# A change to a kernel

A Trainium2 kernel in Tile for eight cores. Each change is traced through the code before it is run; then its result is given, and at the end why.

## The inputs

From the reference program:

~~~python
D_MODEL = 2048
BATCH = 1
SEQ = 512
DEPTH = 1
CTX_LEN = 256
GRID_W = 64
D_MIX = D_MODEL
D_FOURIER = D_MIX // 4
N_FGROUPS = 4
FG_DIM = D_FOURIER // N_FGROUPS
D_SSD = D_MIX - D_FOURIER
SSD_HEAD_DIM = 64
SSD_HEADS = D_SSD // SSD_HEAD_DIM
SSD_GROUPS = 4
HEADS_PER_GROUP = SSD_HEADS // SSD_GROUPS
D_STATE = 128
D_CONV = 5
CONV_DIM = D_SSD + 2 * SSD_GROUPS * D_STATE
CHUNK = 128
D_IN_PROJ = D_FOURIER + D_SSD + CONV_DIM + 2 * SSD_HEADS
D_FF = 4 * D_MODEL
EPS = 1e-6
kernel_name = 'hybrid_fnet_ssd_dit_trunk'
_drawn_inputs = setup_float32
def setup_float32(seed: int = 0) -> dict:
    key = jax.random.key(0)
    ks = jax.random.split(key, 24)
    f32 = jnp.float32
    nrm = lambda k, shape, s: jax.random.normal(k, shape, f32) * s
    u_dt = jax.random.uniform(ks[12], (DEPTH, 2, SSD_HEADS), f32)
    dt0 = jnp.exp(u_dt * (np.log(0.1) - np.log(0.001)) + np.log(0.001)).astype(f32)
    dt_bias = dt0 + jnp.log(-jnp.expm1(-dt0))
    return {
        'x': nrm(ks[0], (BATCH, SEQ, D_MODEL), 1.0),
        'c': nrm(ks[1], (BATCH, D_MODEL), 1.0),
        'ctx': nrm(ks[2], (BATCH, CTX_LEN, D_MODEL), 1.0),
        'c_ctx': nrm(ks[3], (D_MODEL,), 1.0),
        'w_ada': nrm(ks[4], (DEPTH, D_MODEL, 6 * D_MODEL), 0.5 * D_MODEL ** -0.5),
        'b_ada': nrm(ks[5], (DEPTH, 6 * D_MODEL), 0.02),
        'g_mix': 1.0 + nrm(ks[6], (DEPTH, D_MODEL), 0.02),
        'w_in': nrm(ks[7], (DEPTH, D_MODEL, D_IN_PROJ), D_MODEL ** -0.5),
        'conv_w': nrm(ks[8], (DEPTH, D_CONV, CONV_DIM), D_CONV ** -0.5),
        'conv_b': nrm(ks[9], (DEPTH, CONV_DIM), 0.02),
        'dt_bias': dt_bias,
        'a_log': jnp.log(jax.random.uniform(ks[10], (DEPTH, 2, SSD_HEADS), f32, 1.0, 16.0)),
        'd_skip': 1.0 + nrm(ks[11], (DEPTH, SSD_HEADS), 0.1),
        'g_ssd_norm': 1.0 + nrm(ks[13], (DEPTH, D_SSD), 0.02),
        'w_fourier': nrm(ks[14], (DEPTH, N_FGROUPS, FG_DIM, FG_DIM), FG_DIM ** -0.5),
        'w_out': nrm(ks[15], (DEPTH, D_MIX, D_MODEL), D_MIX ** -0.5),
        'g_mlp': 1.0 + nrm(ks[16], (DEPTH, D_MODEL), 0.02),
        'w_mlp1': nrm(ks[17], (DEPTH, D_MODEL, D_FF), D_MODEL ** -0.5),
        'w_mlp2': nrm(ks[18], (DEPTH, D_FF, D_MODEL), D_FF ** -0.5),
        'g_final': 1.0 + nrm(ks[19], (D_MODEL,), 0.02),
    }
def setup_float32(seed=0):
    import zlib
    import numpy as np
    out = dict(_drawn_inputs(seed))
    spreads = {}
    factors = {'ctx': 5.314,
     'c_ctx': 5.732,
     'g_mix': 7.429,
     'conv_b': 7.465,
     'd_skip': 35.752,
     'g_ssd_norm': 23.375,
     'g_mlp': 6.397,
     'g_final': 8.479}
    for name, (base, spread) in spreads.items():
        noise = np.random.default_rng([zlib.crc32(name.encode()), seed]).standard_normal(out[name].shape)
        drawn = base * np.exp(spread * noise) if base else spread * noise
        out[name] = __import__('jax').numpy.asarray(drawn.astype(out[name].dtype))
    for name, factor in factors.items():
        out[name] = (out[name] * factor).astype(out[name].dtype)
    return out
def setup_inputs():
    return {k: jnp.asarray(v).astype(jnp.bfloat16) for k, v in setup_float32(0).items()}
~~~

## The kernel

This version passes the check below. Parts that the changes do not touch are left out, as marked.

~~~python
import contextlib
import numpy as np
import ml_dtypes
import concourse.bass as bass
from concourse import mybir
from concourse.libnrt import PhysicalAddress, get_dma_mask_from_physical, logical_to_physical_core_id
from concourse.kernels.custom_comms.operand import DstId, remote_transfer
BF = mybir.dt.bfloat16
F32 = mybir.dt.float32
ACTF = mybir.ActivationFunctionType
ALU = mybir.AluOpType
AX = mybir.AxisListType
EPS = 1e-6
G8 = [list(range(8))]
G2 = [[2 * i, 2 * i + 1] for i in range(4)]
NE = 8
def input_shard_spec():
    return {}
def _tables():
    i = np.arange(128)
    t, c = i[:, None], i[None, :]
    cb = np.concatenate([(t == c), (t <= c), (t >= c), (t > c), (t < c), np.ones((128, 128))], 1).astype(np.float32)
# ... lines 23 to 38 left out
    def __init__(self, tc, eng):
        self.tc, self.eng = tc, eng
    def __getattr__(self, name):
        f = getattr(self.eng, name)
        return lambda *a, **k: self.tc.keep_in_program_order(f(*a, **k))
# ... lines 44 to 56 left out
def kernel(tc, ins, outs):
# ... lines 58 to 60 left out
    P = nc.gpsimd
    V, S, T = (_Pinned(tc, e) for e in (nc.vector, nc.scalar, nc.tensor))
# ... lines 63 to 73 left out
    with contextlib.ExitStack() as es:
        cst = es.enter_context(tc.sbuf_pool(name="cst", bufs=1))
        wk = es.enter_context(tc.sbuf_pool(name="wk", bufs=1))
# ... lines 77 to 81 left out
        def big(n="big"):
            return ps.tile([128, 512], F32, tag="big", bufs=6, name=n)
        def sml(n):
            return ps.tile([128, 512], F32, tag="trp", bufs=2, name=n)
        def trp(n="trp"):
            return ps.tile([128, 1024], BF, tag="trp", bufs=2, name=n)
        idt = cst.tile([128, 128], BF, name="idt")
        nc.scalar.dma_start(out=idt[:], in_=cb_d[:, 0:128])
        crow = cst.tile([32, 128], BF, name="crow")
# ... lines 91 to 93 left out
        cbt = cst.tile([128, 640], BF, name="cbt")
        upp, low = cbt[:, 0:128], cbt[:, 128:256]
        wmf, wmb, ones = cbt[:, 256:384], cbt[:, 384:512], cbt[:, 512:640]
        xt = xp.tile([96, 2048], BF, name="xt")
        sync.dma_start(out=xt[0:64, :], in_=x_[0, bds(pid * 64, 64), :])
        sync.dma_start(out=xt[64:96, :], in_=ctx_[0, bds(pid * 32, 32), :])
        def ada_load(a, b, after=None):
            r = []
            for h in range(2):
                t = ep.tile([128, 8, 512], BF, tag="ada", bufs=4, name="ada")
                if after is not None:
                    for o in (0, 256):
                        P.tensor_copy(t[0:1, 0, o:o + 1], after)
                ks = slice(h * 1024, (h + 1) * 1024)
                for o, ch in ((0, a), (256, b)):
                    sync.dma_start(out=t[:, :, o:o + 256],
                                   in_=wada[0, ks, bds(pid * 256 + ch * 2048, 256)].rearrange("(k p) c -> p k c", p=128))
                r.append(t)
            return r
        ada0 = ada_load(0, 1)
        gmix = cst.tile([16, 128], BF, name="gmix")
        nc.scalar.dma_start(out=gmix[:], in_=ins["g_mix"][0, :].rearrange("(k p) -> k p", p=128))
        bad = cst.tile([1, 6, 256], BF, name="bad")
        sync.dma_start(out=bad[:], in_=bada[0:1, :].rearrange("o (n c) -> o n c", n=6)[:, :, bds(pid * 256, 256)])
        one1 = cst.tile([1, 32], BF, name="one1")
        P.memset(one1[:], 1.0)
        prm = cst.tile([7, 320], BF, name="prm")
        P.memset(prm[:], 0.0)
        eps = cst.tile([128, 1], F32, name="eps")
        P.memset(eps[:], EPS)
        onef = cst.tile([128, 1], F32, name="onef")
        P.memset(onef[:], 1.0)
        geps = cst.tile([128, 1], F32, name="geps")
        P.memset(geps[:], 192 * EPS)
        nh = cst.tile([128, 1], F32, name="nh")
        P.memset(nh[:], -0.5)
        warm = cst.tile([128, 1], F32, name="warm")
        S.activation(warm[:], onef[:], ACTF.Silu)
        wi = ep.tile([128, 16, 768], BF, name="wi")
        P.memset(wi[:, :, 688:704], 0.0)
        identf = cst.tile([128, 128], F32, name="identf")
        V.tensor_copy(identf[:], ident)
        mf32 = cst.tile([128, 3, 128], F32, name="mf32")
        pt = trp()
        T.transpose(pt[:, 0:32], crow[:], ident[0:32, 0:32])
        csil = cst.tile([128, 2, 16], BF, name="csil")
# ... lines 140 to 142 left out
        gm = cst.tile([128, 16], F32, name="gm")
        V.tensor_copy(gm[:], pg[:, 0:16])
        junk = xp.tile([96, 2048], BF, name="junk")
        sq2 = xp.tile([96, 2], F32, name="sq2")
        S.activation(junk[:, 0:1024], xt[:, 0:1024], ACTF.Square, accum_out=sq2[:, 0:1])
        V.scalar_tensor_tensor(junk[:, 1024:2048], xt[:, 1024:2048], 1.0, xt[:, 1024:2048], ALU.mult, ALU.mult, accum_out=sq2[:, 1:2])
        ms = xp.tile([96, 1], F32, name="ms")
        V.tensor_tensor(ms[:], sq2[:, 0:1], sq2[:, 1:2], ALU.add)
        V.tensor_scalar(ms[:], ms[:], 1.0 / 2048, EPS, ALU.mult, ALU.add)
        rs = xp.tile([96, 1], F32, name="rs")
        P.tensor_tensor(rs[:], ms[:], nh[0:96, :], ALU.pow)
        xs = xp.tile([96, 2048], BF, name="xs")
        xsl = xp.tile([128, 16, 64], BF, name="xsl")
        xsc = cst.tile([128, 16, 32], BF, name="xsc")
        for h in range(2):
            V.tensor_scalar(xs[:, h * 1024:(h + 1) * 1024], xt[:, h * 1024:(h + 1) * 1024], rs[:], None, ALU.mult)
            pt = trp()
            for k in range(8):
# ... lines 161 to 163 left out
            if h == 0:
                S.copy(xsl[:, 0:8, :], pv[:, :, 0:64])
                S.copy(xsc[:, 0:8, :], pv[:, :, 64:96])
            else:
                V.tensor_copy(xsl[:, 8:16, :], pv[:, :, 0:64])
                V.tensor_copy(xsc[:, 8:16, :], pv[:, :, 64:96])
# ... lines 170 to 173 left out
        mrow = xp.tile([2, 512], F32, name="mrow")
# ... lines 175 to 178 left out
        for o in (640, 704):
            V.tensor_copy(wi[0:1, 0, o:o + 1], mrow[0:1, 0:1])
        def wi_load(dst, off, n):
            sync.dma_start(out=wi[:, :, dst:dst + n],
                           in_=win[0, :, bds(off, n)].rearrange("(k p) c -> p k c", p=128))
        sync.dma_start(out=wi[:, :, 640:688], in_=win[0, :, 4608:4656].rearrange("(k p) c -> p k c", p=128))
        wi_load(704, 4096 + pid * 64, 64)
        mall = xp.tile([16, 512], F32, name="mall")
        xl_ = [wk.tile([128, 8, 8, 64], BF, tag="yf", bufs=2, name=f"xal{h}") for h in range(2)]
        xc_ = ep.tile([128, 8, 16, 32], BF, tag="c8", bufs=1, name="xac")
        wrm = big("wrm")
        def keep_busy(n):
            for _ in range(n):
                T.matmul(wrm[:], lhsT=ident[0:96, :], rhs=xs[:, 0:512], start=True, stop=True)
        with tc.collective(replica_groups=G8, shared_outs=[mall[:], xl_[0][:], xl_[1][:], xc_[:]], sems=4) as cc:
            def half(h):
                return cc.remote_dma_broadcast_einops(xl_[h][:].rearrange("p r k c -> p r (k c)"), xsl[:, h * 8:(h + 1) * 8].rearrange("p k c -> p (k c)"), remote_sem=cc.sems[h], repeat="R p f -> S p R f")
# ... lines 196 to 205 left out
            shm = cst.tile([128, 2, 16], F32, name="shm")
            scm1 = cst.tile([128, 2, 16], F32, name="scm1")
# ... lines 208 to 212 left out
            g0 = cst.tile([1, 1], F32, name="g0")
# ... lines 214 to 219 left out
        def xk(k, lat):
            return xl_[k // 8][:, :, k % 8, :] if lat else xc_[:, :, k, :]
        def modulate(k, lat, act):
            v = 0 if lat else 1
            if act:
                S.activation(xk(k, lat), xk(k, lat), ACTF.Identity, scale=scm1[:, v, k:k + 1], bias=shm[:, v, k:k + 1])
            else:
                V.tensor_scalar(xk(k, lat), xk(k, lat), scm1[:, v, k:k + 1], shm[:, v, k:k + 1], ALU.mult, ALU.add)
        for o in (0, 256, 320, 576):
            V.tensor_copy(wi[0:1, 0, o:o + 1], scm1[0:1, 0, 0:1])
# ... lines 230 to 232 left out
        dtp = cst.tile([48, 2], BF, name="dtp")
        sync.dma_start(out=dtp[:, 0:1], in_=ins["dt_bias"][0].rearrange("d h -> (d h)").unsqueeze(1))
        sync.dma_start(out=dtp[:, 1:2], in_=ins["a_log"][0].rearrange("d h -> (d h)").unsqueeze(1))
        sync.dma_start(out=cbt[:], in_=cb_d[:, 128:768])
        cw, cbv = ins["conv_w"], ins["conv_b"]
        for o, off, n in ((0, pid * 192, 192), (192, pid * 64 + 1536, 64), (256, pid * 64 + 2048, 64)):
            sync.dma_start(out=prm[0:5, o:o + n], in_=cw[0, :, bds(off, n)])
            sync.dma_start(out=prm[5:6, o:o + n], in_=cbv[0:1, bds(off, n)])
        sync.dma_start(out=prm[6:7, 0:192], in_=ins["g_ssd_norm"][0:1, bds(pid * 192, 192)])
        sel = cst.tile([48, 6], F32, name="sel")
        sync.dma_start(out=sel[:].rearrange("p (d h) -> p d h", d=2), in_=sel_d[:, :].rearrange("p (d h) -> p d h", d=2)[:, :, bds(pid * 3, 3)])
        wi_load(576, pid * 64, 64)
        wi_load(320, 448 + pid * 192, 256)
        small = cst.tile([8, 196], F32, name="small")
        sync.dma_start(out=small[:], in_=small_d[:, :])
        dsk = cst.tile([3, 1], BF, name="dsk")
        sync.dma_start(out=dsk[:], in_=ins["d_skip"][0, bds(pid * 3, 3)].unsqueeze(1))
        fct = cst.tile([128, 2, 128], BF, name="fct")
        for s in range(2):
            sync.dma_start(out=fct[:, s, :], in_=fc_d[:, bds(s * 192 + 64 - par * 64, 128)])
        wfo = cst.tile([128, 64], BF, name="wfo")
        sync.dma_start(out=wfo[:], in_=ins["w_fourier"][0].rearrange("g c d -> (g c) d")[
            bds(grp * 128, 128), bds(par * 64, 64)])
        gml = cst.tile([2, 128], BF, name="gml")
        sync.dma_start(out=gml[:], in_=ins["g_mlp"][0, bds(pid * 256, 256)].rearrange("(k p) -> k p", p=128))
        gfb = cst.tile([128, 256], BF, name="gfb")
        sync.dma_start(out=gfb[:], in_=ins["g_final"][bds(pid * 256, 256)].partition_broadcast(128))
        xo = cst.tile([128, 4, 256], BF, name="xo")
        sync.dma_start(out=xo[:], in_=x_[0, :, bds(pid * 256, 256)].rearrange("(j p) c -> p j c", p=128))
        ada1 = ada_load(2, 3)
        wo = wk.tile([128, 8, 2, 256], BF, tag="w8", bufs=5, name="wo")
        wos = ins["w_out"][0]
        cds = bds(pid * 256, 256)
        yv = wos[512:2048, cds].rearrange("(r q) c -> q r c", q=192)
        sync.dma_start(out=wo[:, :, 0, :], in_=yv[0:128])
        sync.dma_start(out=wo[0:64, :, 1, :], in_=yv[128:192])
        sync.dma_start(out=wo[64:128, :, 1, :], in_=wos[0:512, cds].rearrange("(r q) c -> q r c", q=64))
        for k in range(16):
            modulate(k, True, k % 3 == 2)
        S.activation(warm[:], onef[:], ACTF.Softplus)
        V.tensor_copy(mf32[:].rearrange("p a b -> p (a b)"), cbt[:, 256:640])
        xpool.__exit__(None, None, None)
        mpool = tc.sbuf_pool(name="mid", bufs=1)
        mid = mpool.__enter__()
        def inproj(off, lat=True, ctx=False):
            r = []
            if lat:
                pl = big("ipl")
                for k in range(16):
                    T.matmul(pl[:].rearrange("p (r c) -> p r c", r=8), lhsT=wi[:, k, off:off + 128], rhs=xk(k, True), start=(k == 0), stop=(k == 15))
                r.append(pl)
            if ctx:
                pc = big("ipc")
                for k in range(16):
                    T.matmul(pc[:, 0:256].rearrange("p (r c) -> p r c", r=8), lhsT=wi[:, k, off:off + 128], rhs=xk(k, False), start=(k == 0), stop=(k == 15))
                r.append(pc)
            return r
        def padl(src, lo):
            t = mid.tile([128, 8, 68], BF, tag="padl", bufs=3, name="padl")
            P.memset(t[lo:128, :, 0:2], 0.0)
            P.memset(t[lo:128, :, 66:68], 0.0)
            V.tensor_copy(t[lo:128, :, 2:66], src[lo:128, :].rearrange("p (r c) -> p r c", r=8))
            return t
        def padc(src):
            t = mid.tile([128, 260], BF, tag="padc", bufs=2, name="padc")
            P.memset(t[:, 0:2], 0.0)
            P.memset(t[:, 258:260], 0.0)
            V.tensor_copy(t[:, 2:258], src[:, 0:256])
            return t
        def diag(q, lo):
            dg = mid.tile([128, 5, 128], BF, tag="dg", bufs=2, name="dg")
            for k in range(5):
                V.tensor_scalar(dg[lo:128, k, :], ident[lo:128, :], q[lo:128, k:k + 1], None, ALU.mult)
            return dg
        def conv_l(dg, pad, lo):
            pcv = big("pcv")
            for k in range(5):
                T.matmul(pcv[lo:128, :].rearrange("p (r c) -> p r c", r=8), lhsT=dg[lo:128, k, lo:128], rhs=pad[lo:128, :, k:k + 64], start=(k == 0), stop=(k == 4))
            return pcv
        def conv_c(dg, pad):
            pcc = big("pcc")
            for k in range(5):
                T.matmul(pcc[:, 0:256], lhsT=dg[:, k, :], rhs=pad[:, k:k + 256], start=(k == 0), stop=(k == 4))
            return pcc
        Cc = mid.tile([128, 512], BF, name="Cc")
        Bc = mid.tile([128, 768], BF, name="Bc")
        dtpf = cst.tile([48, 2], F32, name="dtpf")
        aneg = cst.tile([48, 1], F32, name="aneg")
        asel = cst.tile([48, 6], F32, name="asel")
        dtv = mid.tile([48, 768], F32, tag="s3", bufs=1, name="dtv")
# ... lines 323 to 325 left out
        V.tensor_copy(dtpf[:], dtp[:])
        S.activation(dtv[:, 0:512], dl[0:48, :], ACTF.Softplus, bias=dtpf[:, 0:1])
        padC = padl(dl, 64)
        (dc,) = inproj(T_DC, False, True)
        S.activation(dtv[:, 512:768], dc[0:48, 0:256], ACTF.Softplus, bias=dtpf[:, 0:1])
        S.activation(aneg[:], dtpf[:, 1:2], ACTF.Exp)
        V.tensor_scalar(asel[:], sel[:], aneg[:], -1.0, ALU.mult, ALU.mult)
        (l0,) = inproj(T_X0)
        pp = trp()
        T.transpose(pp[:, 0:7], prm[:, 0:128], ident[0:7, 0:7])
        T.transpose(pp[:, 8:15], prm[:, 128:256], ident[0:7, 0:7])
        T.transpose(pp[:, 16:23], prm[:, 192:320], ident[0:7, 0:7])
        pd = big("pd")
        pdv = pd[:, 0:36].rearrange("p (j d h) -> p d j h", j=6, d=2)
        for j in range(6):
            T.matmul(pd[:, j * 6:j * 6 + 6], lhsT=dtv[:, j * 128:(j + 1) * 128], rhs=sel[:], start=True, stop=True)
        T.matmul(pd[:, 64:70], lhsT=mf32[0:48, 2, :], rhs=asel[:], start=True, stop=True)
        wd = mid.tile([128, 4, 6, 3], F32, name="wd")
        for d in range(2):
            V.tensor_copy(wd[:, 2 + d], pdv[:, d])
        aB = mid.tile([128, 6], F32, name="aB")
        V.tensor_copy(aB[:], pd[:, 64:70])
        dta = mid.tile([128, 2, 6, 3], F32, name="dta")
        V.tensor_tensor(dta[:], wd[:, 2:4], aB[:].rearrange("p (d h) -> p d h", d=2).unsqueeze(2).to_broadcast([128, 2, 6, 3]), ALU.mult)
        dtab = mid.tile([128, 2, 6, 3], BF, name="dtab")
        V.tensor_copy(dtab[:], dta[:])
        q3 = cst.tile([128, 24], F32, name="q3")
        for i in range(3):
            V.tensor_copy(q3[:, i * 8:i * 8 + 7], pp[:, i * 8:i * 8 + 7])
        qx0, qx1b, qc = q3[:, 0:8], q3[:, 8:16], q3[:, 16:24]
        Ws = {}
        def masks(j):
            for h in range(3):
                for d in range(2):
                    W = mid.tile([128, 128], BF, tag="W", bufs=14, name="W")
                    V.tensor_scalar(W[:], (wmf, wmb)[d], dta[:, d, j, h:h + 1], None, ALU.mult)
                    Ws[j, h, d] = W
        Ge = mid.tile([128, 4, 2, 3, 128], BF, name="Ge")
        eC = mid.tile([128, 4, 2, 3, 128], BF, name="eC")
        Ees = {}
        def decay(j):
# ... lines 367 to 370 left out
            Ees[j] = mid.tile([128, 3, 128], BF, tag="Ee", bufs=2, name="Ee")
            S.activation(Ees[j][:].rearrange("p h c -> p (h c)"), pse[:, 0:384], ACTF.Exp)
            for d in range(2):
                pec = big("pec")
                for h in range(3):
                    T.matmul(pec[:, h * 128:(h + 1) * 128], lhsT=dtab[:, d, j, h:h + 1].to_broadcast([128, 128]),
                             rhs=(upp, low)[d], start=True, stop=True)
                S.activation(eC[:, j, d].rearrange("p h c -> p (h c)"), pec[:, 0:384], ACTF.Exp)
        def tri_mask(j):
            for d, tri in ((0, upp), (1, low)):
                V.tensor_tensor(Ge[:, j, d], Ees[j][:], tri.unsqueeze(1).to_broadcast([128, 3, 128]), ALU.mult)
        dskf = cst.tile([3, 1], F32, name="dskf")
# ... lines 383 to 386 left out
        (l1,) = inproj(T_X1B)
        pq = big("pq")
        for d in range(2):
            T.matmul(pq[:, d * 18:(d + 1) * 18], lhsT=mf32[:, d, :], rhs=dta[:, d].rearrange("p j h -> p (j h)"), start=True, stop=True)
        T.matmul(pq[:, 36:72], lhsT=mf32[:, 2, :], rhs=dta[:].rearrange("p d j h -> p (d j h)"), start=True, stop=True)
        sde = mid.tile([128, 2, 6, 3], F32, name="sde")
        S.activation(sde[:].rearrange("p d j h -> p (d j h)"), pq[:, 0:36], ACTF.Exp)
        SEQ = ([4, 5, 0, 1, 2, 3], [5, 4, 3, 2, 1, 0])
        pet = pq[:, 36:72].rearrange("p (d j h) -> p d j h", j=6, d=2)
        etot = mid.tile([128, 6, 2, 3], F32, name="etot")
        S.activation(etot[:, 0:2, 0], pet[:, 0, 4:6], ACTF.Exp)
# ... lines 398 to 402 left out
        decay(0)
        (c1,) = inproj(T_X1B, False, True)
        dg1 = diag(qx1b, 0)
        decay(1)
# ... lines 407 to 409 left out
        dg0 = diag(qx0, 0)
        (c0,) = inproj(T_X0, False, True)
        dft = ep.tile([128, 2, 4, 512], BF, tag="c8", bufs=1, name="dft")
        sync.dma_start(out=dft[:].rearrange("p a b c -> p (a b c)"), in_=dft_d[:, :])
        decay(2)
        tri_mask(0)
# ... lines 416 to 429 left out
        w1 = [wk.tile([128, 16, 256], BF, tag="w8", bufs=5, name="w1") for _ in range(4)]
        def w1_load(q, after, eng=P):
            eng.tensor_copy(w1[q][0:1, 0, 0:1], after)
            sync.dma_start(out=w1[q][:], in_=ins["w_mlp1"][0, :, bds(pid * 1024 + q * 256, 256)].rearrange("(k p) c -> p k c", p=128))
        w1_load(0, Bc[0:1, 0:1])
        x1 = mid.tile([64, 768], BF, name="x1")
        x0 = mid.tile([128, 768], BF, name="x0")
# ... lines 437 to 446 left out
        abf = mid.tile([128, 128], BF, name="abf")
# ... lines 448 to 451 left out
        dch = cst.tile([128, 2], F32, name="dch")
        V.tensor_copy(dch[:, 0:1], pdk[:, 0:1])
        V.tensor_copy(dch[0:64, 1:2], pdk[0:64, 1:2])
        def partial(p, off, ks):
            for k in ks:
                T.matmul(p[:].rearrange("p (r c) -> p r c", r=8), lhsT=wi[:, k, off:off + 128], rhs=xk(k, True), start=(k == 0), stop=(k == 15))
        def scale_c(j):
            js = slice(j * 128, (j + 1) * 128)
            V.tensor_tensor(eC[:, j].rearrange("p d h c -> p (d h) c"), eC[:, j].rearrange("p d h c -> p (d h) c"),
                            Cc[:, js].unsqueeze(1).to_broadcast([128, 6, 128]), ALU.mult)
# ... lines 462 to 465 left out
        xtk = mid.tile([128, 6, 192], BF, name="xtk")
        xw = mid.tile([128, 2, 6, 192], BF, name="xw")
        xq = mid.tile([128, 2, 4, 192], BF, name="xq")
        for js, eng in (((4, 5), S), ((0, 1, 2, 3), V)):
# ... lines 470 to 484 left out
        uT = mid.tile([128, 512], BF, name="uT")
# ... lines 486 to 493 left out
        btk = mid.tile([128, 6, 128], BF, name="btk")
# ... lines 495 to 499 left out
        cbm = mid.tile([128, 4, 128], BF, name="cbm")
        S.copy(cbm[:].rearrange("p j c -> p (j c)"), pcb[:])
        st = mid.tile([128, 5, 192], BF, name="st")
        hb = mid.tile([128, 4, 2, 192], BF, name="hb")
        def scale_g(j):
            V.tensor_tensor(Ge[:, j].rearrange("p d h c -> p (d h) c"), Ge[:, j].rearrange("p d h c -> p (d h) c"),
                            cbm[:, j].unsqueeze(1).to_broadcast([128, 6, 128]), ALU.mult)
        bst = {}
        def step(i, d, cur):
            eng = (P, V)[d]
            nx = mid.tile([128, 192], F32, tag=f"hst{d}", bufs=2, name="hst")
            eng.tensor_tensor(nx[:].rearrange("p (h c) -> p h c", h=3), cur.rearrange("p (h c) -> p h c", h=3),
                              etot[:, i, d].unsqueeze(2).to_broadcast([128, 3, 64]), ALU.mult)
            eng.tensor_tensor(nx[:], nx[:], bst[i] if d else st[:, i], ALU.add)
            return nx[:]
        def keep(i, d):
            S.copy(hb[:, i - 1, d], nxs[i, d])
# ... lines 517 to 537 left out
        sz1 = mid.tile([64, 512], BF, name="sz1")
# ... lines 539 to 543 left out
        uab = mid.tile([128, 4, 128], BF, name="uab")
# ... lines 545 to 547 left out
        sz0 = mid.tile([128, 512], BF, name="sz0")
# ... lines 549 to 551 left out
        ypay = cst.tile([128, 2, 2, 256], BF, name="ypay")
        rowy = cst.tile([1, 2, 256], F32, name="rowy")
# ... lines 554 to 569 left out
        def ssd_pay(hf, py):
            hs = slice(hf * 256, (hf + 1) * 256)
            t1s = [mid.tile([128, 256], BF, tag="yt", bufs=2, name="yt") for _ in range(2)]
            for i, (n, xc) in enumerate(((128, x0), (64, x1))):
                V.scalar_tensor_tensor(t1s[i][0:n, :], xc[0:n, hs], dch[0:n, i:i + 1], py[0:n, i * 256:(i + 1) * 256], ALU.mult, ALU.add)
            for i, (n, sz) in enumerate(((128, sz0), (64, sz1))):
                V.tensor_tensor(t1s[i][0:n, :], t1s[i][0:n, :], sz[0:n, hs], ALU.mult)
                usqs[hf, i] = mid.tile([128, 256], BF, tag="usq", bufs=2, name="usq")
                S.activation(usqs[hf, i][0:n, :], t1s[i][0:n, :], ACTF.Square)
            for i, (n, q) in enumerate(((128, qx0), (64, qx1b))):
                V.tensor_scalar(ypay[0:n, hf, i, :], t1s[i][0:n, :], q[0:n, 6:7], None, ALU.mult)
        def ssd_sq(hf):
            for i, n in enumerate((128, 64)):
                T.matmul(psqs[hf][0:1, 0:256], lhsT=ones[0:n, 0:1], rhs=usqs[hf, i][0:n, :], start=(i == 0), stop=(i == 1))
            S.activation(rowy[:, hf, :], psqs[hf][0:1, 0:256], ACTF.Identity, bias=geps[0:1, :])
# ... lines 585 to 597 left out
        def later(ks):
            for k in ks:
                for i, (ada, o) in enumerate([(ada1, 0), (ada1, 256), (ada2, 0), (ada2, 256)]):
                    T.matmul(p12[32 * i:32 * i + 32, 0:256], lhsT=csil[:, 0, k:k + 1].to_broadcast([128, 32]),
                             rhs=ada[k // 8][:, k % 8, o:o + 256], start=(k == 0), stop=False)
        later(range(8))
        gate = cst.tile([128, 4], F32, name="gate")
        gt2b = cst.tile([128, 256], F32, name="gt2b")
        xoT = cst.tile([128, 2, 512], BF, name="xoT")
        rows = cst.tile([128, 256], F32, name="rows")
        pgs = {}
        def gates_mm():
            pgm = big("pgm")
            for m in range(2):
                T.matmul(pgm[:, m * 128:(m + 1) * 128], lhsT=rows[:, m * 128:(m + 1) * 128], rhs=identf[:], start=True, stop=True)
            ptg = trp()
            T.transpose(ptg[:, 0:2], gml[:], ident[0:2, 0:2])
            pgs["m"], pgs["t"] = pgm, ptg
        def gates_ev():
            pgm, ptg = pgs["m"], pgs["t"]
            pgv = pgm[:, 0:256].rearrange("p (m c) -> p c m", m=2)
            V.tensor_copy(gate[:, 0:2], pgv[:, 0])
            gmf = cst.tile([128, 2], F32, name="gmf")
            V.tensor_copy(gmf[:], ptg[:, 0:2])
            V.scalar_tensor_tensor(gate[:, 2:4], pgv[:, 64], 1.0, gmf[:], ALU.add, ALU.mult)
        def xo_transpose():
            for m in range(2):
                pt = trp()
                for j in range(4):
                    T.transpose(pt[:, j * 128:(j + 1) * 128], xo[:, j, m * 128:(m + 1) * 128], ident)
                S.copy(xoT[:, m, :], pt[:, 0:512])
        yall = [wk.tile([128, 8, 512], BF, tag="yf", bufs=2, name=f"yall{h}") for h in range(2)]
        rally = [cst.tile([8, 256], F32, name=f"rally{h}") for h in range(2)]
        rsg = cst.tile([128, 2, 8], BF, name="rsg")
        gms = cst.tile([128, 2, 8], F32, name="gms")
        def group_pr(h):
            pr = sml("pr")
            for jj in range(2):
                T.matmul(pr[:, jj * 4:jj * 4 + 4], lhsT=rally[h][:, jj * 128:(jj + 1) * 128], rhs=small[:, 192:196], start=True, stop=True)
            S.activation(gms[:, h, :], pr[:, 0:8], ACTF.Sqrt)
        def rsg_of(h):
            with nc.allow_low_precision(reason="matmul operand"):
                V.reciprocal(rsg[:, h, :], gms[:, h, :])
        def group_rms(h):
            group_pr(h)
            rsg_of(h)
        with tc.collective(replica_groups=G8, shared_outs=[t[:] for t in yall + rally], sems=4) as cc:
            def send(h):
                a = cc.remote_dma_broadcast_einops(rally[h][:], rowy[:, h, :], remote_sem=cc.sems[2 * h], repeat="R p f -> S (R p) f")
                b = cc.remote_dma_broadcast_einops(yall[h][:], ypay[:, h].rearrange("p a c -> p (a c)"), remote_sem=cc.sems[2 * h + 1], repeat="R p f -> S p R f")
                return a, b
            inc0 = send(0)
            cc.wait_inc(cc.sems[0], inc0[0], acquire=[rally[0][:]])
# ... lines 651 to 653 left out
            for i in range(4):
                T.matmul(p12[32 * i:32 * i + 32, 0:256], lhsT=one1[:], rhs=bad[:, 2 + i, :], start=False, stop=True)
            inc1 = send(1)
            cc.wait_inc(cc.sems[1], inc0[1], acquire=[yall[0][:]])
            cc.wait_inc(cc.sems[2], inc1[0], acquire=[rally[1][:]])
            cc.wait_inc(cc.sems[3], inc1[1], acquire=[yall[1][:]])
        S.copy(rows[:], p12[:, 0:256])
        mpool.__exit__(None, None, None)
        epool.__exit__(None, None, None)
        late = es.enter_context(tc.sbuf_pool(name="late", bufs=1))
        xall = [late.tile([128, 8, 2, 258 if h == 0 else 256], BF, name=f"xall{h}") for h in range(2)]
        rallx = [late.tile([8, 2, 256], BF, name=f"rallx{h}") for h in range(2)]
        xl = late.tile([128, 2, 512], F32, name="xl")
        xpay = [late.tile([128, 2, 258 if h == 0 else 256], BF, name=f"xpay{h}") for h in range(2)]
        P.memset(xpay[0][:, :, 257:258], 0.0)
        rowx = late.tile([1, 2, 2, 256], BF, name="rowx")
        yavs = [yall[h][:].rearrange("p r (a b) -> p r a b", a=2) for h in range(2)]
        rgbs = [late.tile([128, 4, 256], BF, name=f"rgb{h}") for h in range(2)]
        def spread(h):
            for g2 in range(2):
                prb = big("prb")
                for g in range(2):
                    for jj in range(2):
                        gg = jj * 4 + g2 * 2 + g
                        T.matmul(prb[:, g * 256 + jj * 128:g * 256 + (jj + 1) * 128], lhsT=rsg[:, h, gg:gg + 1].to_broadcast([128, 128]),
                                 rhs=ident, start=True, stop=True)
                S.copy(rgbs[h][:, g2 * 2:g2 * 2 + 2, :].rearrange("p g c -> p (g c)"), prb[:])
        def mult(h, gs):
            yav = yavs[h]
            for g in gs:
                for n, a in ((128, 0), (64, 1)):
                    V.tensor_tensor(yav[0:n, 2 * g:2 * g + 2, a, :], yav[0:n, 2 * g:2 * g + 2, a, :],
                                    rgbs[h][0:n, g, :].unsqueeze(1).to_broadcast([n, 2, 256]), ALU.mult)
        def wout(po, h, Rs, m):
            for r in Rs:
                for a in range(2):
                    T.matmul(po[m][:, 0:256], lhsT=wo[:, r, a, m * 128:(m + 1) * 128], rhs=yavs[h][:, r, a, :], start=(r == 0 and a == 0), stop=(r == 7 and a == 1))
        xsqs = {}
        def evac(po, h):
            hs = slice(h * 256, (h + 1) * 256)
            for m in range(2):
                V.scalar_tensor_tensor(xl[:, m, hs], po[m][:, 0:256], gate[:, m:m + 1], xoT[:, m, hs], ALU.mult, ALU.add)
                xsqs[h, m] = late.tile([128, 256], BF, tag="xsq", bufs=4, name="xsq")
                S.activation(xsqs[h, m][:], xl[:, m, hs], ACTF.Square)
            for m in range(2):
                V.tensor_scalar(xpay[h][:, m, 0:256], xl[:, m, hs], gate[:, 2 + m:3 + m], None, ALU.mult)
        def sumsq(h):
            psx = sml("psx")
            for m in range(2):
                T.matmul(psx[0:1, 0:256], lhsT=ones[:, 0:1], rhs=xsqs[h, m][:], start=(m == 0), stop=(m == 1))
            S.copy(rowx[:, h, 0, :], psx[0:1, 0:256])
            V.tensor_tensor(rowx[:, h, 1, :], psx[0:1, 0:256], rowx[:, h, 0, :], ALU.subtract)
# ... lines 706 to 736 left out
        xlt = late.tile([128, 4, 256], F32, name="xlt")
        def resid(js):
            for j in js:
                p = big("pxl")
                for m in range(2):
                    T.transpose(p[:, m * 128:(m + 1) * 128], xl[:, m, j * 128:(j + 1) * 128], identf[:])
                V.tensor_copy(xlt[:, j, :], p[:, 0:256])
        srow = late.tile([128, 512], BF, name="srow")
        rinv = late.tile([128, 4], F32, name="rinv")
        def stats(h):
            pr = big("pr2")
            for i in range(2):
                T.matmul(pr[:, 0:256], lhsT=ones[0:8, :], rhs=rallx[h][:, i, :], start=(i == 0), stop=(i == 1))
            for jj in range(2):
                for i in range(2):
                    T.matmul(pr[:, 256 + jj:257 + jj], lhsT=rallx[h][:, i, jj * 128:(jj + 1) * 128], rhs=ones[0:8, 0:1], start=(i == 0), stop=(i == 1))
            S.activation(srow[:, h * 256:(h + 1) * 256], pr[:, 0:256], ACTF.Sqrt, bias=eps[:], scale=1.0 / 2048)
            V.tensor_scalar(rinv[:, 2 * h:2 * h + 2], pr[:, 256:258], 1.0 / 2048, EPS, ALU.mult, ALU.add)
        w2 = []
        h1a = [late.tile([128, 8, 1024], BF, name=f"h1a{q}") for q in range(4)]
        w2v = ins["w_mlp2"][0, :, cds].rearrange("(r q a p) c -> q a p r c", r=8, q=4, a=2)
        h1s = [late.tile([128, 2, 512], BF, tag="h1", bufs=4, name="h1") for _ in range(4)]
        bcol = late.tile([128, 4, 2], F32, name="bcol")
        def kloop(q, f, h):
            p = big("pm1")
            n = 257 if h == 0 else 256
            for k in range(16):
                T.matmul(p[:, 0:n], lhsT=w1[q][:, k, f * 128:(f + 1) * 128], rhs=xall[h][:, k // 2, k % 2, 0:n], start=(k == 0), stop=(k == 15))
            return p
        def act(q, f, h, p, t):
            hs = slice(h * 256, (h + 1) * 256)
            if h == 0:
                V.tensor_copy(bcol[:, q, f:f + 1], p[:, 256:257])
            V.scalar_tensor_tensor(t[:, hs], srow[:, hs], bcol[:, q, f:f + 1], p[:, 0:256], ALU.mult, ALU.add)
        def relu2(q, f, t, sl):
            V.scalar_tensor_tensor(h1s[q][:, f, sl], t[:, sl], 0.0, t[:, sl], ALU.max, ALU.mult)
        def rl_tile():
            return late.tile([128, 512], F32, tag="rl", bufs=2, name="rl")
        with tc.collective(replica_groups=G8, shared_outs=[t[:] for t in xall + rallx], sems=4) as cc:
            inc = []
            def sendx(h):
                b = cc.remote_dma_broadcast_einops(xall[h][:].rearrange("p r a c -> p r (a c)"), xpay[h][:].rearrange("p a c -> p (a c)"), remote_sem=cc.sems[2 * h + 1], repeat="R p f -> S p R f")
                a = cc.remote_dma_broadcast_einops(rallx[h][:].rearrange("r i c -> r (i c)"), rowx[:, h].rearrange("o i c -> o (i c)"), remote_sem=cc.sems[2 * h], repeat="R p f -> S (R p) f")
                inc.append((a, b))
            def arrivex(h):
                cc.wait_inc(cc.sems[2 * h + 1], inc[h][1], acquire=[xall[h][:]])
                cc.wait_inc(cc.sems[2 * h], inc[h][0], acquire=[rallx[h][:]])
            sendx(0)
# ... lines 785 to 790 left out
        t0 = [rl_tile() for _ in range(2)]
        for q in range(4):
            if q == 0:
                p0.append(kloop(0, 1, 0))
                resid((0, 1))
                for f in range(2):
                    act(0, f, 0, p0[f], t0[f])
                    relu2(0, f, t0[f], slice(0, 256))
                pgt = big("pgt")
                T.matmul(pgt[:, 0:256], lhsT=mf32[96:97, 2, :], rhs=rows[96:97, :], start=True, stop=True)
                V.tensor_copy(gt2b[:], pgt[:, 0:256])
                p1 = [kloop(0, 0, 1)]
                stats(1)
                p1.append(kloop(0, 1, 1))
                resid((2, 3))
                w1_load(2, xall[1][0:1, 0, 0, 0:1], V)
                w1_load(3, xall[1][0:1, 0, 0, 0:1], V)
                for f in range(2):
                    act(0, f, 1, p1[f], t0[f])
                    relu2(0, f, t0[f], slice(256, 512))
            else:
                for f in range(2):
                    t = rl_tile()
                    for h in range(2):
                        act(q, f, h, kloop(q, f, h), t)
                    relu2(q, f, t, slice(0, 512))
            h1 = h1s[q]
            t = wk.tile([128, 8, 2, 256], BF, tag="w8", bufs=5, name="w2")
            for a in range(2):
                sync.dma_start(out=t[:, :, a, :], in_=w2v[q, a])
            w2.append(t)
            with tc.collective(replica_groups=G8, shared_outs=[h1a[q][:]], sems=1) as cc:
                i0 = cc.remote_dma_broadcast_einops(h1a[q][:], h1[:].rearrange("p a c -> p (a c)"), remote_sem=cc.sems[0], repeat="R p f -> S p R f")
                cc.wait_inc(cc.sems[0], i0, acquire=[h1a[q][:]])
        V.reciprocal(rinv[:], rinv[:])
        units = [(j, 0, 256) for j in range(3)] + [(3, 0, 128), (3, 128, 128)]
        acc = [big("acc") for _ in units]
        def mm2(q, u):
            j, c, n = units[u]
            for R in range(8):
                for a in range(2):
                    T.matmul(acc[u][:, 0:n], lhsT=h1a[q][:, R, a * 512 + j * 128:a * 512 + (j + 1) * 128],
                             rhs=w2[q][:, R, a, c:c + n], start=(q == 0 and R == 0 and a == 0), stop=(q == 3 and R == 7 and a == 1))
        finp = [wk.tile([128, 2, 8, 258], BF, tag="yf", bufs=2, name=f"fin{j}") for j in range(2)]
        fin = [finp[0][:, 0], finp[0][:, 1], finp[1][:, 0]]
        flat = finp[1][:, 1].rearrange("p r c -> p (r c)")
        fin += [flat[:, 0:1024].rearrange("p (r c) -> p r c", r=8), flat[:, 1024:2064].rearrange("p (r c) -> p r c", r=8)]
        sqa = late.tile([128, 1], F32, name="sqa")
        def payload(u):
            j, c, n = units[u]
            t1 = late.tile([128, 256], F32, tag="ft", bufs=2, name="ft")
            V.scalar_tensor_tensor(t1[:, 0:n], acc[u][:, 0:n], rinv[:, j:j + 1], gt2b[:, c:c + n], ALU.mult, ALU.mult)
            V.tensor_tensor(t1[:, 0:n], t1[:, 0:n], xlt[:, j, c:c + n], ALU.add)
            jk = late.tile([128, 256], F32, tag="jk", bufs=1, name="jk")
            pay = late.tile([128, 258], BF, tag="pay", bufs=4, name="pay")
            sq = sqa if u == 3 else late.tile([128, 1], F32, tag="sq", bufs=2, name="sq")
            S.activation(jk[:, 0:n], t1[:, 0:n], ACTF.Square, accum_out=sq[:])
            V.tensor_tensor(pay[:, 0:n], t1[:, 0:n], gfb[:, c:c + n], ALU.mult)
            if u == 3:
                return pay[:, 0:n]
            if u == 4:
                V.tensor_tensor(sq[:], sq[:], sqa[:], ALU.add)
            V.tensor_copy(pay[:, n:n + 1], sq[:])
            V.tensor_tensor(pay[:, n + 1:n + 2], sq[:], pay[:, n:n + 1], ALU.subtract)
            return pay[:, 0:n + 2]
        def rms_of(srcs):
            fss = [late.tile([128, 1], F32, tag="fs", bufs=4, name="fs") for _ in srcs]
            for fs, (src, n) in zip(fss, srcs):
                V.tensor_reduce(fs[:], src[:, :, n:n + 2], axis=AX.XY, op=ALU.add)
                S.activation(fs[:], fs[:], ACTF.Sqrt, bias=eps[:], scale=1.0 / 2048)
            for fs in fss:
                V.reciprocal(fs[:], fs[:])
            return fss
        def finish(js):
            for j, fs in zip(js, rms_of([(fin[j], 256) for j in js])):
                V.tensor_scalar(fin[j][:, :, 0:256], fin[j][:, :, 0:256], fs[:], None, ALU.mult)
                sync.dma_start(out=outs[0][0, j * 128:(j + 1) * 128, :].rearrange("p (r c) -> p r c", r=8), in_=fin[j][:, :, 0:256])
        for q in range(2):
            for u in range(5):
                mm2(q, u)
        with tc.collective(replica_groups=G8, shared_outs=fin, sems=5) as cc:
            inc = []
            def send(u):
                pay = payload(u)
                inc.append(cc.remote_dma_broadcast_einops(fin[u], pay, remote_sem=cc.sems[u], repeat="R p f -> S p R f"))
            def arrive(u):
                cc.wait_inc(cc.sems[u], inc[u], acquire=[fin[u]])
            for u in range(5):
                mm2(2, u)
                mm2(3, u)
                send(u)
                if u == 1:
                    arrive(0)
                    finish([0])
            arrive(1)
            arrive(2)
            finish([1, 2])
            arrive(3)
            arrive(4)
            (fs,) = rms_of([(fin[4], 128)])
            o3 = late.tile([128, 8, 256], BF, name="o3")
            for h in range(2):
                r4 = slice(h * 4, h * 4 + 4)
                for i in range(2):
                    if h == 1 and i == 1:
                        S.activation(o3[:, r4, 128:256], fin[4][:, r4, 0:128], ACTF.Copy, scale=fs[:])
                    else:
                        V.tensor_scalar(o3[:, r4, i * 128:(i + 1) * 128], fin[3 + i][:, r4, 0:128], fs[:], None, ALU.mult)
                sync.dma_start(out=outs[0][0, 384:512, h * 1024:(h + 1) * 1024], in_=o3[:, r4, :].rearrange("p r c -> p (r c)"))
~~~

## The check

Each version is built for the chip and then run in the instruction-level simulator with its race detector on. The run must end, and the outputs must be finite and agree with the reference within bounds. A version can fail by a data race, a semaphore race, a deadlock, NaN or inf, wrong values, a read of memory that it has not written, or a refusal by the build. The simulator fills memory that was never written with NaN and refuses most reads of bytes that still belong to an earlier tile. Tile gives a tile its slot at its first write; tiles of one tag take their slots in the order in which the code first writes them, while other ready work may be reordered; a deadlock over slots is found when the kernel is built.

## Change 1, to the kernel above

~~~diff
--- before.py
+++ after.py
@@ -133,7 +133,6 @@
         P.memset(wi[:, :, 688:704], 0.0)
         identf = cst.tile([128, 128], F32, name="identf")
         V.tensor_copy(identf[:], ident)
-        mf32 = cst.tile([128, 3, 128], F32, name="mf32")
         pt = trp()
         T.transpose(pt[:, 0:32], crow[:], ident[0:32, 0:32])
         csil = cst.tile([128, 2, 16], BF, name="csil")
@@ -240,6 +239,7 @@
             sync.dma_start(out=prm[5:6, o:o + n], in_=cbv[0:1, bds(off, n)])
         sync.dma_start(out=prm[6:7, 0:192], in_=ins["g_ssd_norm"][0:1, bds(pid * 192, 192)])
         sel = cst.tile([48, 6], F32, name="sel")
+        selb = cst.tile([48, 6], BF, name="selb")
         sync.dma_start(out=sel[:].rearrange("p (d h) -> p d h", d=2), in_=sel_d[:, :].rearrange("p (d h) -> p d h", d=2)[:, :, bds(pid * 3, 3)])
         wi_load(576, pid * 64, 64)
         wi_load(320, 448 + pid * 192, 256)
@@ -270,7 +270,6 @@
         for k in range(16):
             modulate(k, True, k % 3 == 2)
         S.activation(warm[:], onef[:], ACTF.Softplus)
-        V.tensor_copy(mf32[:].rearrange("p a b -> p (a b)"), cbt[:, 256:640])
         xpool.__exit__(None, None, None)
         mpool = tc.sbuf_pool(name="mid", bufs=1)
         mid = mpool.__enter__()
@@ -330,6 +329,15 @@
         S.activation(dtv[:, 512:768], dc[0:48, 0:256], ACTF.Softplus, bias=dtpf[:, 0:1])
         S.activation(aneg[:], dtpf[:, 1:2], ACTF.Exp)
         V.tensor_scalar(asel[:], sel[:], aneg[:], -1.0, ALU.mult, ALU.mult)
+        V.tensor_copy(selb[:], sel[:])
+        aselp = cst.tile([48, 2, 6], BF, name="aselp")
+        dtvp = mid.tile([48, 2, 768], BF, name="dtvp")
+        def pair(dst, src):
+            V.tensor_copy(dst[0], src)
+            V.tensor_tensor(dst[1], src, dst[0], ALU.subtract)
+        pair((aselp[:, 0], aselp[:, 1]), asel[:])
+        for cs in (slice(0, 512), slice(512, 768)):
+            pair((dtvp[:, 0, cs], dtvp[:, 1, cs]), dtv[:, cs])
         (l0,) = inproj(T_X0)
         pp = trp()
         T.transpose(pp[:, 0:7], prm[:, 0:128], ident[0:7, 0:7])
@@ -338,8 +346,10 @@
         pd = big("pd")
         pdv = pd[:, 0:36].rearrange("p (j d h) -> p d j h", j=6, d=2)
         for j in range(6):
-            T.matmul(pd[:, j * 6:j * 6 + 6], lhsT=dtv[:, j * 128:(j + 1) * 128], rhs=sel[:], start=True, stop=True)
-        T.matmul(pd[:, 64:70], lhsT=mf32[0:48, 2, :], rhs=asel[:], start=True, stop=True)
+            for i in range(2):
+                T.matmul(pd[:, j * 6:j * 6 + 6], lhsT=dtvp[:, i, j * 128:(j + 1) * 128], rhs=selb[:], start=(i == 0), stop=(i == 1))
+        for i in range(2):
+            T.matmul(pd[:, 64:70], lhsT=ones[0:48, :], rhs=aselp[:, i, :], start=(i == 0), stop=(i == 1))
         wd = mid.tile([128, 4, 6, 3], F32, name="wd")
         for d in range(2):
             V.tensor_copy(wd[:, 2 + d], pdv[:, d])
@@ -349,6 +359,8 @@
         V.tensor_tensor(dta[:], wd[:, 2:4], aB[:].rearrange("p (d h) -> p d h", d=2).unsqueeze(2).to_broadcast([128, 2, 6, 3]), ALU.mult)
         dtab = mid.tile([128, 2, 6, 3], BF, name="dtab")
         V.tensor_copy(dtab[:], dta[:])
+        dtal = mid.tile([128, 2, 6, 3], BF, name="dtal")
+        V.tensor_tensor(dtal[:], dta[:], dtab[:], ALU.subtract)
         q3 = cst.tile([128, 24], F32, name="q3")
         for i in range(3):
             V.tensor_copy(q3[:, i * 8:i * 8 + 7], pp[:, i * 8:i * 8 + 7])
@@ -387,8 +399,10 @@
         (l1,) = inproj(T_X1B)
         pq = big("pq")
         for d in range(2):
-            T.matmul(pq[:, d * 18:(d + 1) * 18], lhsT=mf32[:, d, :], rhs=dta[:, d].rearrange("p j h -> p (j h)"), start=True, stop=True)
-        T.matmul(pq[:, 36:72], lhsT=mf32[:, 2, :], rhs=dta[:].rearrange("p d j h -> p (d j h)"), start=True, stop=True)
+            for i, t in enumerate((dtab, dtal)):
+                T.matmul(pq[:, d * 18:(d + 1) * 18], lhsT=(wmf, wmb)[d], rhs=t[:, d].rearrange("p j h -> p (j h)"), start=(i == 0), stop=(i == 1))
+        for i, t in enumerate((dtab, dtal)):
+            T.matmul(pq[:, 36:72], lhsT=ones, rhs=t[:].rearrange("p d j h -> p (d j h)"), start=(i == 0), stop=(i == 1))
         sde = mid.tile([128, 2, 6, 3], F32, name="sde")
         S.activation(sde[:].rearrange("p d j h -> p (d j h)"), pq[:, 0:36], ACTF.Exp)
         SEQ = ([4, 5, 0, 1, 2, 3], [5, 4, 3, 2, 1, 0])
@@ -658,6 +672,9 @@
             cc.wait_inc(cc.sems[2], inc1[0], acquire=[rally[1][:]])
             cc.wait_inc(cc.sems[3], inc1[1], acquire=[yall[1][:]])
         S.copy(rows[:], p12[:, 0:256])
+        rowp = cst.tile([97, 2, 256], BF, name="rowp")
+        P.tensor_copy(rowp[96:97, 0, :], rows[96:97, :])
+        P.tensor_tensor(rowp[96:97, 1, :], rows[96:97, :], rowp[96:97, 0, :], ALU.subtract)
         mpool.__exit__(None, None, None)
         epool.__exit__(None, None, None)
         late = es.enter_context(tc.sbuf_pool(name="late", bufs=1))
@@ -791,20 +808,21 @@
         t0 = [rl_tile() for _ in range(2)]
         for q in range(4):
             if q == 0:
+                w1_load(2, xall[1][0:1, 0, 0, 0:1], V)
+                w1_load(3, xall[1][0:1, 0, 0, 0:1], V)
                 p0.append(kloop(0, 1, 0))
                 resid((0, 1))
                 for f in range(2):
                     act(0, f, 0, p0[f], t0[f])
                     relu2(0, f, t0[f], slice(0, 256))
                 pgt = big("pgt")
-                T.matmul(pgt[:, 0:256], lhsT=mf32[96:97, 2, :], rhs=rows[96:97, :], start=True, stop=True)
+                for i in range(2):
+                    T.matmul(pgt[:, 0:256], lhsT=ones[96:97, :], rhs=rowp[96:97, i, :], start=(i == 0), stop=(i == 1))
                 V.tensor_copy(gt2b[:], pgt[:, 0:256])
                 p1 = [kloop(0, 0, 1)]
                 stats(1)
                 p1.append(kloop(0, 1, 1))
                 resid((2, 3))
-                w1_load(2, xall[1][0:1, 0, 0, 0:1], V)
-                w1_load(3, xall[1][0:1, 0, 0, 0:1], V)
                 for f in range(2):
                     act(0, f, 1, p1[f], t0[f])
                     relu2(0, f, t0[f], slice(256, 512))
@@ -831,11 +849,11 @@
                 for a in range(2):
                     T.matmul(acc[u][:, 0:n], lhsT=h1a[q][:, R, a * 512 + j * 128:a * 512 + (j + 1) * 128],
                              rhs=w2[q][:, R, a, c:c + n], start=(q == 0 and R == 0 and a == 0), stop=(q == 3 and R == 7 and a == 1))
-        finp = [wk.tile([128, 2, 8, 258], BF, tag="yf", bufs=2, name=f"fin{j}") for j in range(2)]
-        fin = [finp[0][:, 0], finp[0][:, 1], finp[1][:, 0]]
-        flat = finp[1][:, 1].rearrange("p r c -> p (r c)")
-        fin += [flat[:, 0:1024].rearrange("p (r c) -> p r c", r=8), flat[:, 1024:2064].rearrange("p (r c) -> p r c", r=8)]
-        sqa = late.tile([128, 1], F32, name="sqa")
+        finp = [wk.tile([128, 2, 2080], BF, tag="yf", bufs=2, name=f"fin{j}") for j in range(2)]
+        def view(t, o, n):
+            return t[:, o:o + 8 * n].rearrange("p (r c) -> p r c", r=8)
+        fin = [view(finp[0][:, 0], 0, 258), view(finp[0][:, 1], 0, 258), view(finp[1][:, 0], 0, 258),
+               view(finp[1][:, 1], 0, 130), view(finp[1][:, 1], 1040, 130)]
         def payload(u):
             j, c, n = units[u]
             t1 = late.tile([128, 256], F32, tag="ft", bufs=2, name="ft")
@@ -843,28 +861,20 @@
             V.tensor_tensor(t1[:, 0:n], t1[:, 0:n], xlt[:, j, c:c + n], ALU.add)
             jk = late.tile([128, 256], F32, tag="jk", bufs=1, name="jk")
             pay = late.tile([128, 258], BF, tag="pay", bufs=4, name="pay")
-            sq = sqa if u == 3 else late.tile([128, 1], F32, tag="sq", bufs=2, name="sq")
-            S.activation(jk[:, 0:n], t1[:, 0:n], ACTF.Square, accum_out=sq[:])
+            S.activation(jk[:, 0:n], t1[:, 0:n], ACTF.Square, accum_out=pay[:, n:n + 2].bitcast(F32))
             V.tensor_tensor(pay[:, 0:n], t1[:, 0:n], gfb[:, c:c + n], ALU.mult)
-            if u == 3:
-                return pay[:, 0:n]
-            if u == 4:
-                V.tensor_tensor(sq[:], sq[:], sqa[:], ALU.add)
-            V.tensor_copy(pay[:, n:n + 1], sq[:])
-            V.tensor_tensor(pay[:, n + 1:n + 2], sq[:], pay[:, n:n + 1], ALU.subtract)
             return pay[:, 0:n + 2]
-        def rms_of(srcs):
-            fss = [late.tile([128, 1], F32, tag="fs", bufs=4, name="fs") for _ in srcs]
-            for fs, (src, n) in zip(fss, srcs):
-                V.tensor_reduce(fs[:], src[:, :, n:n + 2], axis=AX.XY, op=ALU.add)
-                S.activation(fs[:], fs[:], ACTF.Sqrt, bias=eps[:], scale=1.0 / 2048)
-            for fs in fss:
-                V.reciprocal(fs[:], fs[:])
-            return fss
-        def finish(js):
-            for j, fs in zip(js, rms_of([(fin[j], 256) for j in js])):
-                V.tensor_scalar(fin[j][:, :, 0:256], fin[j][:, :, 0:256], fs[:], None, ALU.mult)
-                sync.dma_start(out=outs[0][0, j * 128:(j + 1) * 128, :].rearrange("p (r c) -> p r c", r=8), in_=fin[j][:, :, 0:256])
+        def total(u):
+            n = units[u][2]
+            fs = late.tile([128, 1], F32, tag="fs", bufs=4, name="fs")
+            V.tensor_reduce(fs[:], fin[u][:, :, n:n + 2].bitcast(F32), axis=AX.XY, op=ALU.add)
+            return fs
+        def root(fs, bias):
+            S.activation(fs[:], fs[:], ACTF.Sqrt, bias=bias[:], scale=1.0 / 2048)
+        def finish(j, fs):
+            V.reciprocal(fs[:], fs[:])
+            V.tensor_scalar(fin[j][:, :, 0:256], fin[j][:, :, 0:256], fs[:], None, ALU.mult)
+            sync.dma_start(out=outs[0][0, j * 128:(j + 1) * 128, :].rearrange("p (r c) -> p r c", r=8), in_=fin[j][:, :, 0:256])
         for q in range(2):
             for u in range(5):
                 mm2(q, u)
@@ -881,13 +891,26 @@
                 send(u)
                 if u == 1:
                     arrive(0)
-                    finish([0])
-            arrive(1)
+                    fs = total(0)
+                    root(fs, eps)
+                    finish(0, fs)
+                if u == 2:
+                    arrive(1)
+                    fs = total(1)
+                    root(fs, eps)
+                if u == 3:
+                    finish(1, fs)
             arrive(2)
-            finish([1, 2])
+            fs = total(2)
+            root(fs, eps)
+            finish(2, fs)
             arrive(3)
+            fs3 = total(3)
+            V.tensor_scalar(fs3[:], fs3[:], 1.0 / 2048, EPS, ALU.mult, ALU.add)
             arrive(4)
-            (fs,) = rms_of([(fin[4], 128)])
+            fs = total(4)
+            root(fs, fs3)
+            V.reciprocal(fs[:], fs[:])
             o3 = late.tile([128, 8, 256], BF, name="o3")
             for h in range(2):
                 r4 = slice(h * 4, h * 4 + 4)
@@ -896,4 +919,4 @@
                         S.activation(o3[:, r4, 128:256], fin[4][:, r4, 0:128], ACTF.Copy, scale=fs[:])
                     else:
                         V.tensor_scalar(o3[:, r4, i * 128:(i + 1) * 128], fin[3 + i][:, r4, 0:128], fs[:], None, ALU.mult)
-                sync.dma_start(out=outs[0][0, 384:512, h * 1024:(h + 1) * 1024], in_=o3[:, r4, :].rearrange("p r c -> p (r c)"))
+                (sync, nc.scalar)[h].dma_start(out=outs[0][0, 384:512, h * 1024:(h + 1) * 1024], in_=o3[:, r4, :].rearrange("p r c -> p (r c)"))
~~~

### Trace

1. The diff, in order.
   - `mf32` (cst, 1536 B per partition) and its fill from `cbt[:, 256:640]` go away.
   - `selb` [48,6] BF, `aselp` [48,2,6] BF and `dtvp` [48,2,768] BF arrive, with a helper `pair` that writes a high and a low half.
   - The `pd` matmuls become bf16 pairs over columns 0:36 and 64:70.
   - `dtal` is added, and the `pq` matmuls become pairs over 0:36 and 36:72.
   - `rowp` [97,2,256] BF is written by `P`, and `pgt` becomes a pair on partition 96.
   - `w1_load(2)` and `w1_load(3)` move to the top of the `q == 0` branch (tag `w8`, 5 slots).
   - `finp` becomes [128,2,2080], with five views of row pitch 258, 258, 258, 130, 130.
   - `payload` writes its sum of squares as fp32 through a bitcast of two bf16 columns; `sq` and `sqa` go.
   - `rms_of` is split into `total`, `root` and `finish`, and the arrivals are rescheduled. The last output DMA goes to `nc.scalar`.

2. Do the constants match? `mf32` held `cbt[:, 256:640]` as three blocks. `cbt` names columns 256:384 `wmf`, 384:512 `wmb` and 512:640 `ones`, so blocks 0, 1, 2 are those names. The new operands read `cbt` itself, filled by `sync.dma_start(out=cbt[:], ...)` long before. Every printed read of `mf32` is replaced. The body of `decay` and other lines are left out and are not guessed at.

3. Is anything read before it is written? `selb` is written by `V.tensor_copy(selb[:], sel[:])`, before `pd`. `aselp` receives both halves from `asel`. `dtvp` receives 0:512 and 512:768 in both halves, so j=0 reads 0:128, j=3 reads 384:512 and j=5 reads 640:768, all written. `dtal` follows `dtab`. `rowp` is only written and read on partition 96. All are filled.

4. PSUM flags. For j=0, i=0 starts on columns 0:6 and i=1 adds there at once. The start for j=1 clears the whole bank's bits; the Trainium skill's PSUM page says that bits and not data are cleared, and that only a group still open would be harmed. Group j=0 has already had both matmuls. The same holds for j=5, for 64:70, and for `pq` at 0:18, 18:36 and 36:72. `T` is pinned in program order, so no group interleaves. `pgt` is one group of two.

5. Values. `lhsT=dtvp[:, i, ...]` is [48,128] and `selb` is [48,6], giving [128,6]. High plus low bf16 keeps about 16 bits, and the sum is fp32. The masks were already bf16 in `cbt`, so only the data side is rounded. `selb` is exact if the table holds zeros and ones; the name and use as a selector suggest that, though the line that makes the table is left out.

6. `rowp` operands. `P` reads `rows` in SBUF, not PSUM, which GpSimd may do. The subtract mixes fp32 with bf16 as `step` does on `P` with `nx` and `st`. Both instructions use partition 96, so one Q7 core serves them. The matmul has both operands starting at partition 96 with K=1. Rows 96:128 of `p12` come from i=3, so `rows` is written there.

7. Space in the mid phase, in bytes per partition rounded to 32, from the printed tiles. cst: 24480 before; less 1536, plus 32 + 32 + 1024, is 24032. wk: `w8` 5 × 8192 = 40960, `yf` 2 × 8320 = 16640, in all 57600. ep: ada 32768, wi 24576, c8 8192, in all 65536. mid: 60928 before, plus 3072 and 96, is 64096. The total is 211264 against about 208 KiB, leaving about 1,600. Almost every printed gap stands around a tile line, so a large hidden tile is not indicated. The late phase sums to about 207000 and grows little. It fits on the printed lines.

8. Can the earlier `w1_load` block `V` for ever? It reads `xall[1]`, which needs each peer's second payload, made by `evac` of half 1. The old branch read `xall[1]` in `kloop(0, 0, 1)` with no arrival call printed between, so the arrival stands before the branch, in lines left out. Peers reach that send before this point in `V`'s order. `kloop(0, 1, 0)` runs on `T` and needs only a `big` slot freed by earlier work. `V` waits longer, and nothing that it waits for lies behind it.

9. Tag `w8`: `wo` and four `w1` fill five slots. `w1[2]` and `w1[3]` still come before the first `w2`, which takes the slot of `wo`. The order of first writes is unchanged.

10. `finp` views. A 258 view ends at 8 × 258 = 2064 of 2080. The 130 views cover 0:1040 and 1040:2080, disjoint. Fp32 alignment: row pitches are 516 and 260 bytes; the statistic sits at byte 512 or 256 of a row; half 1 begins at byte 4160; the last view begins 2080 further. All are multiples of 4. In `pay` the offsets are 512 and 256. `total` reduces [128,8,1] fp32.

11. Are both statistic columns written before the send? `S.activation(..., accum_out=pay[:, n:n + 2].bitcast(F32))` writes four bytes and `V.tensor_tensor` writes 0:n; the remote transfer reads `pay[:, 0:n + 2]`. Shapes agree: 258 for u=0..2, 130 for u=3 and 4. The dependency passes through a bitcast of the same tile.

12. Could the low half of an fp32 read as bf16 NaN? As a bit pattern it can, about one value in 256. Those columns are only moved by `remote_dma_broadcast_einops` between equal dtypes and read again as fp32; no arithmetic takes them as bf16. A finiteness check on the copy itself would object, and no printed line shows one. This remains the largest doubt.

13. The tail. At u=1, `total(0)`, `root`, `finish(0)`. At u=2, after `send(2)`, `arrive(1)` needs the peers' second sends, already issued. At u=3, `finish(1, fs)` uses the `fs` of u=2, not overwritten between. `fs` has 4 buffers and five tiles: the fifth takes the slot of u=0, whose last read is in `finish(0)`. `pay` has 4 and five uses; u=4 waits for the send of u=0, which waits on nothing later.

14. The last block: `fs3` = total/2048 + EPS, then sqrt(total4/2048 + `fs3`), the mean over all 2048 columns with EPS once. `bias=fs3` is a [128,1] fp32 operand. The `nc.scalar` DMA reads `o3` half 1, written by `V` and `S`, tracked as tile accesses; the two output halves are disjoint.

15. No fault is met. The riskiest new access is the fp32 statistic carried in two bf16 columns; `fin[u][:, :, n:n + 2].bitcast(F32)` reads back the same four aligned bytes that `accum_out` wrote. The rest of the doubt is step 12 and the roughly 1,600 bytes of step 7. A pass is forecast.

Verdict before the run: it passes the check (chance of passing: 77 in 100).

### Result

The version produced NaN or inf.

~~~text
concourse.bass_interp.WorkerFailure: Worker process crashed during simulation: 8 (exit code 1)
Worker 8 raised bass_rust.NonfiniteError: pay_2190 has 1 nan elements, 0.0030281007751937986%
~~~

## Trying a fix

Step 12 found it: `pay_2190` has one NaN, and 0.00303% is one of 128 × 258 bf16 elements, so the low half of one fp32 statistic was read as bf16. The repair must send fp32 words: a finite bf16 upper half keeps every word finite.

~~~diff
--- before.py
+++ after.py
@@ -850,9 +850,10 @@
                     T.matmul(acc[u][:, 0:n], lhsT=h1a[q][:, R, a * 512 + j * 128:a * 512 + (j + 1) * 128],
                              rhs=w2[q][:, R, a, c:c + n], start=(q == 0 and R == 0 and a == 0), stop=(q == 3 and R == 7 and a == 1))
-        finp = [wk.tile([128, 2, 2080], BF, tag="yf", bufs=2, name=f"fin{j}") for j in range(2)]
+        finp = [wk.tile([128, 2, 1040], F32, tag="yf", bufs=2, name=f"fin{j}") for j in range(2)]
         def view(t, o, n):
             return t[:, o:o + 8 * n].rearrange("p (r c) -> p r c", r=8)
-        fin = [view(finp[0][:, 0], 0, 258), view(finp[0][:, 1], 0, 258), view(finp[1][:, 0], 0, 258),
-               view(finp[1][:, 1], 0, 130), view(finp[1][:, 1], 1040, 130)]
+        fin = [view(finp[0][:, 0], 0, 129), view(finp[0][:, 1], 0, 129), view(finp[1][:, 0], 0, 129),
+               view(finp[1][:, 1], 0, 65), view(finp[1][:, 1], 520, 65)]
+        finb = [f.bitcast(BF) for f in fin]
         def payload(u):
             j, c, n = units[u]
@@ -861,12 +862,13 @@
             V.tensor_tensor(t1[:, 0:n], t1[:, 0:n], xlt[:, j, c:c + n], ALU.add)
             jk = late.tile([128, 256], F32, tag="jk", bufs=1, name="jk")
-            pay = late.tile([128, 258], BF, tag="pay", bufs=4, name="pay")
-            S.activation(jk[:, 0:n], t1[:, 0:n], ACTF.Square, accum_out=pay[:, n:n + 2].bitcast(F32))
-            V.tensor_tensor(pay[:, 0:n], t1[:, 0:n], gfb[:, c:c + n], ALU.mult)
-            return pay[:, 0:n + 2]
+            pay = late.tile([128, 129], F32, tag="pay", bufs=4, name="pay")
+            payb = pay[:].bitcast(BF)
+            S.activation(jk[:, 0:n], t1[:, 0:n], ACTF.Square, accum_out=pay[:, n // 2:n // 2 + 1])
+            V.tensor_tensor(payb[:, 0:n], t1[:, 0:n], gfb[:, c:c + n], ALU.mult)
+            return pay[:, 0:n // 2 + 1]
         def total(u):
-            n = units[u][2]
+            n = units[u][2] // 2
             fs = late.tile([128, 1], F32, tag="fs", bufs=4, name="fs")
-            V.tensor_reduce(fs[:], fin[u][:, :, n:n + 2].bitcast(F32), axis=AX.XY, op=ALU.add)
+            V.tensor_reduce(fs[:], fin[u][:, :, n:n + 1], axis=AX.XY, op=ALU.add)
             return fs
         def root(fs, bias):
@@ -874,6 +876,6 @@
         def finish(j, fs):
             V.reciprocal(fs[:], fs[:])
-            V.tensor_scalar(fin[j][:, :, 0:256], fin[j][:, :, 0:256], fs[:], None, ALU.mult)
-            sync.dma_start(out=outs[0][0, j * 128:(j + 1) * 128, :].rearrange("p (r c) -> p r c", r=8), in_=fin[j][:, :, 0:256])
+            V.tensor_scalar(finb[j][:, :, 0:256], finb[j][:, :, 0:256], fs[:], None, ALU.mult)
+            sync.dma_start(out=outs[0][0, j * 128:(j + 1) * 128, :].rearrange("p (r c) -> p r c", r=8), in_=finb[j][:, :, 0:256])
         for q in range(2):
             for u in range(5):
@@ -917,6 +919,6 @@
                 for i in range(2):
                     if h == 1 and i == 1:
-                        S.activation(o3[:, r4, 128:256], fin[4][:, r4, 0:128], ACTF.Copy, scale=fs[:])
+                        S.activation(o3[:, r4, 128:256], finb[4][:, r4, 0:128], ACTF.Copy, scale=fs[:])
                     else:
-                        V.tensor_scalar(o3[:, r4, i * 128:(i + 1) * 128], fin[3 + i][:, r4, 0:128], fs[:], None, ALU.mult)
+                        V.tensor_scalar(o3[:, r4, i * 128:(i + 1) * 128], finb[3 + i][:, r4, 0:128], fs[:], None, ALU.mult)
                 (sync, nc.scalar)[h].dma_start(out=outs[0][0, 384:512, h * 1024:(h + 1) * 1024], in_=o3[:, r4, :].rearrange("p r c -> p (r c)"))
~~~

The send and the receiving views now move 129 or 65 fp32 words per row, and no bf16 view used covers the statistic. A word of two finite bf16 values is a finite fp32. Byte counts stay at 516 for `pay` and 8320 for `finp`, so space is unchanged. The new risk is the narrowing bitcast of strided views and its dependency tracking; a fault later in the tail, hidden until now, is the smaller remaining doubt. Chance of passing: 82 in 100.

The patched version passed the check.

The run confirms that fp32 views in the send and in `finp` satisfy the check, and that narrowing bitcasts of strided views build and agree with the reference; the patched version was not run on a chip. Words and places stay the same, so the patch only quiets the check. It gives up no overlap and no part of the change. The try says that the repair must send fp32 words, which is too strict: the high and low bf16 pair that the kernel sent before the change also keeps every element finite. No hunk was tested alone. No other printed place packs fp32 into bf16.

## Why change 1 failed

The element count in the message shows that `pay` was tested as bf16. No arithmetic takes the statistic columns in that dtype, so the test for finiteness also covers data that is only moved. The message does not name the instruction, and the patch changed the dtype of the tile and of the send together, so the runs do not show which of the two dtypes decides. Before the change `V.tensor_copy(pay[:, n:n + 1], sq[:])` and the subtraction after it put true bf16 numbers in both columns.

On a chip the send moves bytes between equal dtypes and `total` reads the same word as fp32, so only the checker objects.

The trace in hindsight. Step 12 met the cause, with nearly the right rate, but left it as a doubt and not as a fault: "A finiteness check on the copy itself would object, and no printed line shows one." The check names "NaN or inf" as a failure without limiting it to the outputs, so a NaN seen in the payload counts too. The step also stopped at a rate per value. The low 16 bits are a NaN for 254 of 65536 patterns, about 1 in 258. Over 128 rows, five payloads and eight cores that is 5120 words and roughly 20 NaNs expected, so this was no residual doubt.

Step 11 closed on the bytes and the dependency without asking in which dtype the send sees them, and step 15 then ranked the place as riskiest yet closed it by byte identity. The sums in step 7 for the changed tiles recount correctly. Its remark that the late phase "grows little" is false, though harmless: cst loses 448 bytes, `sq` and `sqa` free 96 and `finp` adds 128, so that phase shrinks by 416 bytes per partition.

To carry over. When a change packs fp32 words into a bf16 tile through a bitcast, check every later access made in the tile's own dtype, copies and sends included, and multiply the chance of a NaN bit pattern (about 1 in 258 per low half) by the number of words sent.
